# A change to a kernel

A Trainium2 kernel in raw Bass. Each change is traced through the code before it is run; then its result is given, and at the end why.

## The inputs

From the reference program:

~~~python
D_MODEL = 2048
BATCH = 1
SEQ = 128
DEPTH = 1
DEC_BATCH = 1
DEC_SEQ = 512
PAST_LEN = 128
GRID_W = 64
DN_HEADS = 8
DN_DK = 128
DN_DV = 128
DN_CONV = 5
ML_HEADS = 4
ML_DK = 128
ML_DV = 256
CHUNK = 64
N_EXPERTS = 16
EC_CAPACITY = 2
D_EXPERT = 1024
N_MOD = 6
EPS = 1e-6
DN_QK = DN_HEADS * DN_DK
DN_V = DN_HEADS * DN_DV
ML_QK = ML_HEADS * ML_DK
ML_V = ML_HEADS * ML_DV
DN_CONV_CH = 2 * DN_QK + DN_V
IN_SIZES = (DN_QK, DN_QK, DN_V, DN_V, 2 * DN_HEADS, 2 * DN_HEADS,
            ML_QK, ML_QK, ML_V, ML_V, 2 * ML_HEADS, 2 * ML_HEADS,
            D_MODEL, D_MODEL)
D_IN = sum(IN_SIZES)
kernel_name = 'hybrid_deltanet_mlstm_ec_diffusion_step'
_drawn_inputs = setup_inputs
def setup_inputs(seed: int = 0) -> dict:
    key = jax.random.key(seed)
    ks = iter(jax.random.split(key, 40))
    f32 = jnp.float32
    D = D_MODEL
    def nrm(shape, scale):
        return jax.random.normal(next(ks), shape, f32) * scale
    def gain(shape):
        return 1.0 + nrm(shape, 0.02)
    dt = jnp.exp(jax.random.uniform(next(ks), (DEPTH, 2, DN_HEADS), f32, -6.9, -2.3))
    a_init = jax.random.uniform(next(ks), (DEPTH, 2, DN_HEADS), f32, 1.0, 16.0)
    f_bias = jax.random.uniform(next(ks), (DEPTH, 2, ML_HEADS), f32, 3.0, 6.0)
    return {
        'x_prompt': nrm((BATCH, SEQ, D), 1.0),
        'x_sample': nrm((DEC_BATCH, DEC_SEQ, D), 1.0),
        'state_dn': nrm((DEC_BATCH, DEPTH, 2, DN_HEADS, DN_DK, DN_DV), 0.1),
        'state_ml_c': nrm((DEC_BATCH, DEPTH, 2, ML_HEADS, ML_DK, ML_DV), 0.1),
        'state_ml_n': nrm((DEC_BATCH, DEPTH, 2, ML_HEADS, ML_DK), 0.1),
        'state_ml_m': nrm((DEC_BATCH, DEPTH, 2, ML_HEADS), 0.5),
        'c': nrm((DEC_BATCH, D), 1.0),
        'c_ctx': nrm((D,), 1.0),
        'w_mod': nrm((DEPTH, D, N_MOD * D), 0.5 * D ** -0.5),
        'b_mod': nrm((DEPTH, N_MOD * D), 0.02),
        'pre1_gain': gain((DEPTH, D)),
        'w_in': nrm((DEPTH, D, D_IN), D ** -0.5),
        'b_in': nrm((DEPTH, D_IN), 0.02),
        'dn_conv_w': nrm((DEPTH, DN_CONV, DN_CONV_CH), DN_CONV ** -0.5),
        'dn_a_log': jnp.log(a_init),
        'dn_dt_bias': dt + jnp.log(-jnp.expm1(-dt)),
        'dn_onorm': gain((DEPTH, DN_DV)),
        'ml_i_bias': nrm((DEPTH, 2, ML_HEADS), 0.1),
        'ml_f_bias': f_bias,
        'ml_onorm': gain((DEPTH, ML_HEADS, ML_DV)),
        'w_up_a': nrm((DEPTH, DN_V, D), DN_V ** -0.5),
        'w_up_b': nrm((DEPTH, ML_V, D), ML_V ** -0.5),
        'w_out': nrm((DEPTH, D, D), D ** -0.5),
        'post1_gain': gain((DEPTH, D)),
        'pre2_gain': gain((DEPTH, D)),
        'w_router': nrm((DEPTH, D, N_EXPERTS), D ** -0.5),
        'w_gate': nrm((DEPTH, N_EXPERTS, D, D_EXPERT), D ** -0.5),
        'w_up': nrm((DEPTH, N_EXPERTS, D, D_EXPERT), D ** -0.5),
        'w_down': nrm((DEPTH, N_EXPERTS, D_EXPERT, D), D_EXPERT ** -0.5),
        'post2_gain': gain((DEPTH, D)),
    }
def setup_inputs(seed=0):
    import zlib
    import numpy as np
    out = dict(_drawn_inputs(seed))
    spreads = {}
    factors = {'state_ml_c': 2.963,
     'state_ml_n': 4.22,
     'state_ml_m': 2.889,
     'ml_onorm': 4.866,
     'post1_gain': 3.479,
     'post2_gain': 8.0}
    for name, (base, spread) in spreads.items():
        noise = np.random.default_rng([zlib.crc32(name.encode()), seed]).standard_normal(out[name].shape)
        drawn = base * np.exp(spread * noise) if base else spread * noise
        out[name] = jnp.asarray(drawn.astype(out[name].dtype))
    for name, factor in factors.items():
        out[name] = (out[name] * factor).astype(out[name].dtype)
    return out
~~~

## The kernel

This version passes the check below. Parts that the changes do not touch are left out, as marked.

~~~python
from contextlib import ExitStack
import numpy as np
import concourse.bass as bass
from concourse import mybir
ALU = mybir.AluOpType
ACT = mybir.ActivationFunctionType
F32 = mybir.dt.float32
F32R = mybir.dt.float32r
BF16 = mybir.dt.bfloat16
U32 = mybir.dt.uint32
AX = mybir.AxisListType
P = 128
D = 2048
KT = D // P
NP_TOK, NS_TOK = 128, 512
T = NP_TOK + NS_TOK
TT = T // P
GRID_W = 64
ROWS = NS_TOK // GRID_W
H_DN, H_ML, DV_ML = 8, 4, 256
N_EXP, F_EXP = 16, 1024
EXP_SLOTS, EXP_AHEAD = 8, 4
CAP_P, CAP_S = 2 * NP_TOK // N_EXP, 2 * NS_TOK // N_EXP
# ... lines 24 to 28 left out
QK_TILES, V_TILES, PERM_TILES, RASTER_TILES = 16, 8, 16, 48
# ... lines 30 to 52 left out
def wait(eng, sem, value):
    if not (isinstance(value, int) and value == 0):
        eng.wait_ge(sem, value)
class Bank:
    def __init__(self, tensor, filled, emptied, fills):
        self.t, self.filled, self.emptied = tensor, filled, emptied
        self.order = {f: n for n, f in enumerate(fills)}
# ... lines 60 to 68 left out
        self.sem = sem
# ... lines 70 to 86 left out
def col(ap3, t, a, b):
    n = ap3.shape[2]
    return ap3.rearrange("p t n -> p (t n)")[:, bass.ds(t * n + a, b - a)]
# ... lines 90 to 106 left out
HI_SLOTS = 3
# ... lines 108 to 119 left out
FRONT_PLACE = {load: place for place, load in enumerate(FRONT_LOADS)}
def part_number(p, j):
    return 7 * p + j
def phase_front(nc, k):
    def overlay(stack, specs):
        return [stack.enter_context(nc.sbuf_tensor(n, shape, dt)) for n, shape, dt in specs]
    QUARTER = [P, HALF_K, P]
    TOKENS = [P, HALF_K, HALF_T]
    with ExitStack() as mem:
        def sb(name, shape, dt=F32):
            return mem.enter_context(nc.sbuf_tensor(name, shape, dt))
# ... lines 131 to 143 left out
        PARTS = ("x0", "x1", "x2", "x3", "b21", "b12", "b11")
# ... lines 145 to 172 left out
        CV = T + 4
        S_RAW, S_CV = NP_TOK + 6, NP_TOK + 4
        CUT = CHUNKS[0][1] - NP_TOK
# ... lines 176 to 186 left out
        s = {n: k.sem(n) for n in ("chan_in", "const_in", "rowp_in", "cond_ready", "rows_zeroed", "x_rooted", "x_normed",
                                   "x_turned", "mod_used", "mod_copied", "mod_turned", "mod_stored", "a1_ready",
                                   "h_affine", "h_high", "h_low", "win_high", "win_low", "proj_summed", "evac", "conv",
# ... lines 190 to 192 left out
                                   "part_summed", "p1_copied", "out_made", "slot_in", "gated_out")}
        k.rows_out, k.last_stored = k.sem("rows_out"), k.sem("last_stored")
        vec_rows = rows[:, 0:P]
        landed = [k.sem(f"front_landed{b}") for b in range(FRONT_SLOTS)]
# ... lines 197 to 209 stand in the diff
        def columns_of(rows_ap, r0, r1):
            return rows_ap[:, NP_TOK:T].rearrange("p (c r) -> p r c", r=ROWS)[:, r0:r1, :]
        def grid(src):
            return src.rearrange("p (r c) -> p r c", c=GRID_W)
        with nc.Block() as block:
            @block.sync
            def _(sp):
                sp.dma_start(k.chan[:], k.d_chan).then_inc(s["chan_in"], 16)
                sp.dma_start(k.const[:], k.d_const).then_inc(s["const_in"], 16)
                for place, (kind, n) in enumerate(FRONT_LOADS):
                    slot = place % FRONT_SLOTS
                    if place >= FRONT_SLOTS:
                        old, m = FRONT_LOADS[place - FRONT_SLOTS]
                        sp.wait_ge(s["mod_used" if old == "mod" else "win_low"], m + 1)
# ... lines 224 to 236 left out
                sp.wait_ge(s["win_low"], N_CLASSIC - 2)
                load_part(0, T3, "b12_in")
                sp.wait_ge(s["win_low"], N_CLASSIC - 1)
                load_part(0, B11, "b11_in")
                sp.wait_ge(s["win_low"], N_CLASSIC)
# ... lines 242 to 260 left out
            def _(pool):
                pool.memset(rows[:], 0.0)
                pool.drain().then_inc(s["rows_zeroed"], 1)
                for kk in range(KT):
                    pool.wait_ge(s["h_affine"], kk + 1)
                    pool.tensor_copy(k.h_hi[:, :, kk, :], h32[kk % 2][:].rearrange("p (r t) -> p r t", r=2)
                                     ).then_inc(s["h_high"], 1)
                for n in range(N_TILES - 2):
                    p = (n - PAIR_TILE) // 2
                    if n < QK_TILES:
# ... lines 271 to 288 left out
            def _(pe):
# ... lines 290 to 309 left out
                        pe.wait_ge(s["mod_stored"], g)
                    for u in range(4):
                        mm = pe.transpose(mod_turn(g)[:, u * P:(u + 1) * P], rows[:, u * P:(u + 1) * P], k.ident)
                    mm.then_inc(s["mod_turned"], 1)
# ... lines 314 to 321 stand in the diff
                    hi, lo = w_hi[1 - b], w_lo[1 - b]
                    for wt, hs in ((hi, (k.h_hi, k.h_lo)), (lo, (k.h_hi,))):
                        for h in hs:
                            for c in range(2):
                                mm = pe.matmul(bank[b][c][:, 0:HALF_T], wt[:, kk, :], h[:, c, kk, :],
                                               start=(kk == 0 and wt is hi and h is k.h_hi),
                                               stop=(kk == KT - 1 and wt is lo))
                    return mm
                def first_products(kk):
                    pe.wait_ge(s["h_low"], kk + 1)
# ... lines 332 to 342 stand in the diff
                    n = i * 4 + (base + u)
                    pe.wait_ge(s["sq"], n + 1)
                    pe.wait_ge(s["root"], n + 1)
                    pe.matmul(k.bank[4][:], k.ones, sq[:, NP_TOK:T], start=True, stop=True)
                    pe.matmul(k.bank[5][:, 0:P], k.ones, sq[:, 0:NP_TOK], start=True, stop=True
                              ).then_inc(s["ones"], 1)
                def part_products(p, j):
                    m = part_number(p, j)
                    pe.wait_ge(s["part_low"], m + 1)
                    hi, lo = part_hi[m % HI_SLOTS], part_lo(p, j)
                    left_hi, left_lo = left[j]
                    for kk in range(HALF_K):
                        for x, (w, a) in enumerate(((hi[:, kk, :], left_hi), (hi[:, kk, :], left_lo),
                                                    (lo[:, kk, :], left_hi))):
# ... lines 357 to 370 left out
                pe.wait_ge(s["win_low"], 1)
                for q in range(KT + 13, 2 * KT):
                    first_products(2 * (q - KT - 13))
                    first_products(2 * (q - KT - 13) + 1)
                    mod_chunk(q)
# ... lines 376 to 391 stand in the diff
                    project(0, 0, o)
                    if o == T_MLQ + 1:
                        pe.wait_ge(s["gates_read"], 1)
                        pe.wait_ge(s["mod_stored"], 2)
# ... lines 396 to 439 left out
            def _(act):
# ... lines 441 to 459 left out
                        cp = act.activation(rows[32 * j:32 * j + 2, :], mod_sum(g)[32 * j:32 * j + 2, :], ACT.Copy)
                    cp.then_inc(s["mod_copied"], 1)
                def affine(kk):
# ... lines 463 to 469 stand in the diff
                    op.then_inc(s["h_affine"], 1)
                def high(o):
                    place = FRONT_PLACE["win", o]
# ... lines 473 to 475 left out
                def to_raw(n):
# ... lines 477 to 479 left out
                    act.activation(raw[b][:, 2:2 + NP_TOK], bank[b][0][:, 0:P], ACT.Identity, bias=bias(n))
# ... lines 481 to 483 left out
                def silu(n, out):
                    act.wait_ge(s["conv"], n + 3)
                    act.activation(out[:, 0:NP_TOK], cv[:, 0:NP_TOK], ACT.Silu)
                    act.activation(out[:, NP_TOK:T], cv[:, S_CV:S_CV + NS_TOK], ACT.Silu).then_inc(s["silu"], 1)
                def roots(n):
# ... lines 489 to 491 left out
                    act.activation(rt[:, 0:NP_TOK], k.bank[5][:, 0:P], ACT.Sqrt, bias=bi, scale=sc)
                    act.activation(rt[:, NP_TOK:T], k.bank[4][:], ACT.Sqrt, bias=bi, scale=sc
# ... lines 494 to 509 left out
                for n in range(1, QK_TILES):
# ... lines 511 to 514 left out
                for n in range(QK_TILES, T_MLQ):
                    to_raw(n)
                    high(n + 2)
                    if n == QK_TILES:
# ... lines 519 to 521 left out
                def to_columns(out, banks, b, r0=0, r1=P):
                    out = out[r0:r1, NP_TOK:T].rearrange("p (c r) -> p r c", r=ROWS)
                    cut = CUT // GRID_W
                    for dst, src in ((out[:, 0:cut, :], banks[0][r0:r1, P:P + CUT]),
                                     (out[:, cut:ROWS, :], banks[1][r0:r1, 0:NS_TOK - CUT])):
                        ev = act.activation(dst, grid(src), ACT.Identity, bias=b)
# ... lines 528 to 530 left out
                act.activation(gm[:, 0:NP_TOK], gate_banks[0][0:48, 0:P], ACT.Identity, bias=bias(GATE_TILE)[0:48])
                act.activation(gm[0:32, NP_TOK:NP_TOK + CUT], gate_banks[0][0:32, P:P + CUT], ACT.Identity,
                               bias=bias(GATE_TILE)[0:32])
                act.activation(gm[0:32, NP_TOK + CUT:T], gate_banks[1][0:32, 0:NS_TOK - CUT], ACT.Identity,
# ... lines 535 to 538 left out
                def s_high(i, out, src):
                    act.wait_ge(s["s_sum"], i + 1)
                    act.activation(out, src, ACT.Copy).then_inc(s["s_high"], 1)
# ... lines 542 to 550 left out
                for o in range(T_MLQ + 1, N_CLASSIC):
# ... lines 552 to 554 left out
                    act.activation(ob[n % 2][:, 0:NP_TOK], bank[b][0][:, 0:P], ACT.Identity, bias=bias(n))
# ... lines 556 to 594 left out
            def _(dve):
# ... lines 596 to 604 left out
                def store_mod(g):
                    dve.wait_ge(s["mod_turned"], g + 1)
                    src = mod_turn(g)[:].rearrange("p (u j c) -> p u j c", u=4, j=4)
                    for part_ in (0, 1) if g < 2 else (g,):
                        j0, jn, m0 = (2 * part_, 2, part_ * KT + 8 * g) if g < 2 else (0, 4, part_ * KT)
                        add = dve.tensor_tensor(
                            k.modT[:, m0:m0 + 4 * jn, :].rearrange("p (j u) c -> p u j c", j=jn),
                            src[:, :, j0:j0 + jn, 0:2],
                            k.chan[:, V_BMOD + m0:V_BMOD + m0 + 4 * jn].rearrange("p (j u) -> p u j", j=jn).unsqueeze(3)
                            .to_broadcast([P, 4, jn, 2]), ALU.add)
                    add.then_inc(s["mod_stored"], 1)
                def first_gain(g):
                    dve.drain()
                    for c in range(2):
                        op = dve.scalar_tensor_tensor(
                            out=k.a1[:, 8 * g:8 * g + 8, c], in0=k.modT[:, KT + 8 * g:KT + 8 * g + 8, c], scalar=1.0,
                            in1=k.chan[:, V_PRE1 + 8 * g:V_PRE1 + 8 * g + 8], op0=ALU.add, op1=ALU.mult)
                    dve.drain().then_inc(s["a1_ready"], 1)
                def h_low(kk):
                    dve.wait_ge(s["h_high"], kk + 1)
                    dve.tensor_tensor(k.h_lo[:, :, kk, :], h32[kk % 2][:].rearrange("p (r t) -> p r t", r=2),
                                      k.h_hi[:, :, kk, :].bitcast(F32), ALU.subtract).then_inc(s["h_low"], 1)
                def low(o):
                    dve.wait_ge(s["win_high"], o + 1)
                    dve.tensor_tensor(w_lo[1 - o % 2][:].rearrange("p k n -> p (k n)"),
                                      ring[FRONT_PLACE["win", o] % FRONT_SLOTS][:],
                                      w_hi[1 - o % 2][:].rearrange("p k n -> p (k n)").bitcast(F32), ALU.subtract
                                      ).then_inc(s["win_low"], 1)
                def convolve(n):
                    dve.wait_ge(s["evac"], n + 3)
                    dve.wait_ge(s["silu"], n + 1)
                    for j in range(5):
                        tap = k.chan[:, V_CONV + 5 * n + j:V_CONV + 5 * n + j + 1]
                        src = raw[n % 2][:, j:j + CV]
                        if j == 0:
                            dve.tensor_scalar(cv[:], src, tap, None, ALU.mult)
                        else:
                            last = dve.scalar_tensor_tensor(out=cv[:], in0=src, scalar=tap, in1=cv[:],
                                                            op0=ALU.mult, op1=ALU.add)
# ... lines 644 to 659 left out
                for kk in range(KT // 2):
                    h_low(kk)
# ... lines 662 to 665 left out
                for kk in range(KT // 2, KT):
                    h_low(kk)
# ... lines 668 to 673 left out
                for n in range(1, QK_TILES):
# ... lines 675 to 678 left out
                for n in range(QK_TILES, T_MLQ):
                    convolve(n)
                    low(n + 2)
                    if n == QK_TILES:
# ... lines 683 to 688 left out
                def s_low(i, lo, hi, src):
                    dve.wait_ge(s["s_high"], i + 1)
                    dve.tensor_tensor(lo, src, full(hi), ALU.subtract).then_inc(s["s_low"], 1)
# ... lines 692 to 717 left out
                combine(s1, full(a_hi[1][0]), full(a_hi[1][1]), ALU.add)
                combine(s1, s1, full(a_lo[1][0]), ALU.add)
                combine(s1, s1, full(a_lo[1][1]), ALU.add).then_inc(s["s_sum"], 1)
# ... lines 721 to 726 left out
                combine(s3_sum[:], s3_sum[:], full(a_lo[0][0]), ALU.add)
# ... lines 728 to 743 left out
                def add_out(out, src, b, other):
                    return dve.scalar_tensor_tensor(out=out, in0=src, scalar=b, in1=other, op0=ALU.add, op1=ALU.add)
                for p in range(N_PAIRS):
# ... lines 747 to 754 left out
                    if p == 0:
                        combine(s4_sum, s4_sum, full(s2_lo[:]), ALU.subtract)
                        combine(s4_sum, s4_sum, full(a_lo[0][1]), ALU.add).then_inc(s["s_sum"], 1)
# ... lines 758 to 800 left out
                    dve.tensor_tensor(c21, shaped(bank_c[:, 0:HALF_T]), c21, ALU.add).then_inc(s["out_made"], 1)
# ... lines 802 to 828 left out
def phase_deltanet(nc, k):
    with ExitStack() as mem:
        def sb(name, shape):
            return mem.enter_context(nc.sbuf_tensor(name, shape, F32))
# ... lines 833 to 841 left out
        S = [[sb(f"S{'ps'[x]}{q}", [P, 4, P]) for q in range(4)] for x in range(2)]
# ... lines 843 to 871 left out
        with nc.Block() as block:
# ... lines 873 to 901 left out
            def _(pool):
# ... lines 903 to 907 left out
                def diagonals(step, tiles, _):
                    for q, d, h0 in QUADS:
                        if not isinstance(step, int):
                            A[q].wait_filled(pool, step + -1, "G")
                        c = d * 8 + h0
                        pool.tensor_tensor(dg[q][:], all_heads(k.ident), per_head(col(k.G[:], tiles[d], c, c + 4), P),
# ... lines 914 to 922 left out
            def _(pe):
                def fill(bank, step, name, args, width=P):
                    bank.wait_free(pe, step, name)
                    for h in range(4):
                        terms = args(h)
                        for n, (lhs, rhs) in enumerate(terms):
# ... lines 929 to 931 left out
                def turn(bank, step, name, src):
                    bank.wait_free(pe, step, name)
                    for h in range(4):
                        mm = pe.transpose(bank.t[:, h * P:(h + 1) * P], src(h), k.ident)
                    mm.then_inc(bank.filled, 1)
                def body(step, tiles, x):
# ... lines 938 to 957 left out
                    for n, s in enumerate(LEVELS[1:], 1):
# ... lines 959 to 988 left out
                for d, lhs in enumerate((k.tri[0], k.tri[1], k.ones)):
# ... lines 990 to 994 left out
            def _(act):
# ... lines 996 to 1007 left out
                def body(step, tiles, x):
# ... lines 1009 to 1013 left out
                    for q, d, h0 in QUADS:
                        A[q].wait_filled(act, step, "G")
                        for h in range(4):
                            c = d * 8 + h0 + h
                            ex = act.activation(DT[q][:, h, :], A[q].t[:, h * P:(h + 1) * P], ACT.Exp,
                                                bias=col(k.nG[:], tiles[d], c, c + 1))
                        ex.then_inc(A[q].emptied, 1)
                    for n, s in enumerate(LEVELS[1:], 1):
# ... lines 1022 to 1034 left out
                    for q, d, h0 in QUADS:
                        A[q].wait_filled(act, step, "P")
                        for h in range(4):
                            c = d * 8 + h0 + h
                            act.activation(vn[q][:, h, :], A[q].t[:, h * P:(h + 1) * P], ACT.Copy,
                                           scale=col(k.beta[:], tiles[d], c, c + 1))
                            ex = act.activation(vs[q][:, h, :], A[q].t[:, h * P:(h + 1) * P], ACT.Copy,
                                                scale=col(k.bw[:], tiles[d], c, c + 1))
# ... lines 1043 to 1045 left out
            def _(dve):
                dve.tensor_tensor(x24[:, :, 0:16], k.gates[:, :, 16:32], all_heads(k.rowp[:, R_DT:R_DT + 16], TT),
                                  ALU.add)
# ... lines 1049 to 1056 left out
                dve.tensor_tensor(k.ci[:], k.gates[:, :, 32:40], all_heads(k.rowp[:, R_IB:R_IB + 8], TT), ALU.add)
                dve.wait_ge(ba, 1)
                dve.scalar_tensor_tensor(out=gg[:], in0=x24[:], scalar=0.0, in1=l24[:], op0=ALU.max, op1=ALU.add)
# ... lines 1060 to 1086 left out
                def body(step, tiles, x):
# ... lines 1088 to 1093 left out
                    for q, d, h0 in QUADS:
                        A[q].wait_filled(dve, step, "KK")
                        A[q].wait_emptied(dve, step, "G")
                        for h in range(4):
                            c = d * 8 + h0 + h
                            op = dve.scalar_tensor_tensor(
                                out=NT[q // 2][:, 1 - d, h, :], in0=A[q].t[:, h * P:(h + 1) * P],
                                scalar=col(k.beta[:], tiles[d], c, c + 1), in1=DT[q][:, h, :],
# ... lines 1102 to 1106 left out
                    for n, s in enumerate(LEVELS):
# ... lines 1108 to 1123 left out
                    for q, d, h0 in QUADS:
# ... lines 1125 to 1127 left out
                        for h in range(4):
                            c = d * 8 + h0 + h
                            o = col(k.o_dn[:], tiles[d], (h0 + h) * P, (h0 + h + 1) * P)
                            op = dve.scalar_tensor_tensor(out=o, in0=B[q].t[:, h * P:(h + 1) * P],
                                                          scalar=col(k.eG[:], tiles[d], c, c + 1), in1=o,
                                                          op0=ALU.mult, op1=ALU.add)
# ... lines 1134 to 1137 left out
                        for h in range(4):
                            c = d * 8 + h0 + h
                            op = dve.scalar_tensor_tensor(out=R[q][:, h, :], in0=A[q].t[:, h * P:(h + 1) * P],
                                                          scalar=col(k.neg_eG[:], tiles[d], c, c + 1),
                                                          in1=vtok[q][:, h, :], op0=ALU.mult, op1=ALU.add)
                        op.then_inc(A[q].emptied, 1)
                    dve.drain()
                    for q, d, h0 in QUADS:
# ... lines 1146 to 1148 left out
                        o = col(k.o_dn[:], tiles[d], h0 * P, (h0 + 4) * P)
                        dve.tensor_tensor(o, o, A[q].t[:], ALU.add).then_inc(A[q].emptied, 1)
                        B[q].wait_filled(dve, step, "S")
                        for h in range(4):
                            c = d * 8 + h0 + h
                            op = dve.scalar_tensor_tensor(out=S[x][q][:, h, :], in0=S[x][q][:, h, :],
                                                          scalar=col(k.eT[:], tiles[d], c, c + 1),
                                                          in1=B[q].t[:, h * P:(h + 1) * P], op0=ALU.mult, op1=ALU.add)
# ... lines 1157 to 1163 left out
def phase_mlstm(nc, k):
    DA = DV_ML + 1
    with ExitStack() as mem:
        def sb(name, shape):
            return mem.enter_context(nc.sbuf_tensor(name, shape, F32))
# ... lines 1169 to 1173 left out
        nu = dirs("numerator", [P, 4, DA])
        S = [dirs(f"C{'ps'[x]}", [P, 4, DA]) for x in range(2)]
        m = [dirs(f"m{'ps'[x]}", [P, 4]) for x in range(2)]
        M, nM, mx, nMl, inter, enm, carry, wS, rden, bM = (
            dirs(n, [P, 4]) for n in ("M", "negM", "maxC", "negMend", "inter", "exp_neg_m", "carry", "wend",
                                      "rden", "bM"))
        bank = [{f: Bank(k.bank[4 * d + n], k.sem(f"ml{f}_filled{d}"), k.sem(f"ml{f}_emptied{d}"), M_FILLS[f])
                 for n, f in enumerate("ABCD")} for d in range(2)]
        landed2 = [[k.sem(f"ml_landed{b}_{d}") for d in range(2)] for b in range(2)]
# ... lines 1183 to 1188 stand in the diff
        def steps(eng, body):
            body(0, (0, 0), 0, 0, 1)
            with eng.Fori(0, (TT - 1) // 2) as i:
                body(i * 2 + 1, (i * 2 + 1, i * -2 + (TT - 1)), 1, 1, i + 1)
                body(i * 2 + 2, (i * 2 + 2, i * -2 + (TT - 2)), 1, 0, i + 2)
        def gate(t3, tiles, d, h=None):
            a, b = (4 * d, 4 * d + 4) if h is None else (4 * d + h, 4 * d + h + 1)
            return col(t3[:], tiles[d], a, b)
        with nc.Block() as block:
            @block.sync
            def _(sp):
# ... lines 1200 to 1205 left out
                for d in range(2):
                    sp.dma_start(S[1][d][:, :, 0:DV_ML], k.d_smc[d].rearrange("h p n -> p h n")).then_inc(state_in, 16)
                    for h in range(4):
                        sp.dma_start(S[1][d][:, h, DV_ML:DA], k.d_smn[d, h:h + 1, :].rearrange("a p -> p a")
# ... lines 1210 to 1220 left out
                for d in range(2):
                    sp.dma_start(k.o_smc[d].rearrange("h p n -> p h n"), S[0][d][:, :, 0:DV_ML]).then_inc(state_out, 16)
                    for h in range(4):
                        sp.dma_start(k.o_smn[d, h:h + 1, :].rearrange("a p -> p a"), S[0][d][:, h, DV_ML:DA]
# ... lines 1225 to 1228 left out
            def _(pool):
# ... lines 1230 to 1234 left out
                pool.memset(k.o_ml[:], 0.0)
                pool.drain().then_inc(o_zeroed, 1)
                def body(step, tiles, x, buf, loads):
                    for d in range(2):
                        if not isinstance(step, int):
# ... lines 1240 to 1244 left out
            def _(pe):
                pe.wait_ge(s[0]["ready"], 1)
                def body(step, tiles, x, buf, loads):
                    staged = staged2[buf]
                    for d in range(2):
# ... lines 1250 to 1255 left out
                        for n, f in enumerate("BC"):
# ... lines 1257 to 1302 left out
            def _(act):
                act.wait_ge(s[0]["ready"], 1)
                def body(step, tiles, x, buf, loads):
                    for d in range(2):
                        b = bank[d]
                        b["A"].wait_filled(act, step, "kT")
                        if not isinstance(step, int):
                            act.wait_ge(s[d]["kw"], step)
                        act.activation(ktok[d][:], h4(b["A"].t[:]), ACT.Copy).then_inc(b["A"].emptied, 1)
                        for n, f in enumerate("BC"):
                            b[f].wait_filled(act, step, ("v01", "v23")[n])
                            act.activation(vtok[d][:, 2 * n:2 * n + 2, 0:DV_ML],
                                           b[f].t[:].rearrange("p (h n) -> p h n", h=2), ACT.Copy
                                           ).then_inc(b[f].emptied, 1)
                    for d in range(2):
                        b = bank[d]
                        b["D"].wait_filled(act, step, "Mbc")
                        if not isinstance(step, int):
# ... lines 1321 to 1328 left out
                        for t4 in (inter, enm, carry, wS):
                            act.activation(t4[d][:], t4[d][:], ACT.Exp)
                        act.drain().then_inc(s[d]["scalars"], 1)
                    for h in range(4):
# ... lines 1333 to 1338 stand in the diff
                        act.activation(square[:, h, :], col(k.o_dn[:], tiles[0], h * P, (h + 1) * P), ACT.Square,
                                       accum_out=col(k.dn_ms[:], tiles[0], h, h + 1))
                steps(act, body)
                act.drain()
                act.activation(k.dn_rs[:], k.dn_ms[:], ACT.Sqrt, bias=k.eps, scale=1.0 / P).then_inc(dn_rooted, 1)
            @block.vector
            def _(dve):
                dve.wait_ge(s[0]["ready"], 1)
                for d in range(2):
# ... lines 1348 to 1362 stand in the diff
                        b["D"].wait_filled(dve, step, "Cbc")
                        dve.tensor_reduce(mx[d][:], h4(b["D"].t[:]), AX.X, ALU.max).then_inc(b["D"].emptied, 1)
                        dve.drain()
                        dve.tensor_tensor(M[d][:], mx[d][:], m[x][d][:], ALU.max)
                        dve.drain()
                        dve.tensor_scalar(nM[d][:], M[d][:], -1.0, None, ALU.mult)
                        dve.tensor_tensor(inter[d][:], m[x][d][:], M[d][:], ALU.subtract)
                        dve.tensor_tensor(bM[d][:], M[d][:], gate(k.b_ml, tiles, d), ALU.add)
                        dve.drain()
                        dve.tensor_scalar(enm[d][:], bM[d][:], -1.0, None, ALU.mult)
# ... lines 1373 to 1379 stand in the diff
                        dve.tensor_tensor(carry[d][:], m[x][d][:], nMl[d][:], ALU.add)
                        dve.tensor_tensor(wS[d][:], gate(k.ci, tiles, d), nMl[d][:], ALU.add)
                        dve.drain().then_inc(s[d]["expo"], 1)
                        dve.tensor_tensor(m[x][d][:], gate(k.b_tot, tiles, d), nMl[d][:], ALU.subtract)
# ... lines 1384 to 1389 stand in the diff
                        dve.tensor_scalar(wS[d][:], wS[d][:], K_SCALE, None, ALU.mult)
                        dve.drain()
                        dve.tensor_tensor(kw[d][:], ktok[d][:], per_head(wS[d][:], P), ALU.mult
                                          ).then_inc(s[d]["kw"], 1)
                    for h in range(4):
                        for d in range(2):
# ... lines 1396 to 1399 left out
                            dve.tensor_tensor(nu[d][:, h, :], nu[d][:, h, :], b[fp].t[:, 0:DA], ALU.add
                                              ).then_inc(b[fp].emptied, 1)
                    for h in range(4):
                        for d in range(2):
                            f = bank[d]["BC"[h % 2]]
                            f.wait_filled(dve, step, f"S{h}")
                            dve.scalar_tensor_tensor(out=S[x][d][:, h, :], in0=S[x][d][:, h, :],
                                                     scalar=carry[d][:, h:h + 1], in1=f.t[:, 0:DA],
                                                     op0=ALU.mult, op1=ALU.add).then_inc(f.emptied, 1)
# ... lines 1409 to 1411 left out
                    for d in range(2):
                        dve.tensor_tensor(rden[d][:].unsqueeze(2), nu[d][:, :, DV_ML:DA], nu[d][:, :, DV_ML:DA], ALU.mult)
                        dve.tensor_scalar(mx[d][:].unsqueeze(2), nu[d][:, :, DV_ML:DA], -1.0, None, ALU.mult)
                    dve.drain()
                    for d in range(2):
                        dve.tensor_tensor(rden[d][:].unsqueeze(2), nu[d][:, :, DV_ML:DA], mx[d][:].unsqueeze(2), ALU.max)
                    dve.drain()
                    for d in range(2):
                        dve.tensor_tensor(rden[d][:], rden[d][:], enm[d][:], ALU.max)
                    dve.drain()
                    for d in range(2):
                        dve.reciprocal(rden[d][:], rden[d][:])
# ... lines 1424 to 1430 stand in the diff
    with ExitStack() as mem:
        def sb(name, shape):
            return mem.enter_context(nc.sbuf_tensor(name, shape, F32))
        square = k.ybT.rearrange("p k t -> p (k t)").rearrange("p (t h n) -> p t h n", t=TT, h=H_ML)
# ... lines 1435 to 1443 left out
        with nc.Block() as block:
# ... lines 1445 to 1457 left out
            def _(act):
                for t in range(TT):
                    for h in range(H_ML):
                        act.activation(square[:, t, h, :], k.o_ml[:, t, h * DV_ML:(h + 1) * DV_ML], ACT.Square,
                                       accum_out=ml_ms[:, t, h:h + 1])
                act.drain()
                act.activation(ml_rs[:], ml_ms[:], ACT.Sqrt, bias=k.eps, scale=1.0 / DV_ML).then_inc(ml_rooted, 1)
# ... lines 1465 to 1468 left out
                for t in range(TT):
                    for h in range(H_ML):
                        v = k.o_ml[:, t, h * DV_ML:(h + 1) * DV_ML]
# ... lines 1472 to 1474 left out
            def _(dve):
# ... lines 1476 to 1478 left out
                def gate(b, t):
                    y, g = ((k.yaT, k.z_gate), (k.ybT, k.mo_gate))[b]
                    for half in range(2):
                        dve.wait_ge(turned, 2 * TT * b + 2 * t + half + 1)
                        src, cs = h4(bank(b, t, half)[:]), slice(4 * half, 4 * half + 4)
                        if b == 1 and t > 0:
                            w0, wn = (t - 1) * (P // ROWS), P // ROWS
                            for j in range(4):
                                def raster(a):
                                    return a[:, 4 * half + j, NP_TOK:T].rearrange("p (r c) -> p c r", r=ROWS)[
                                        :, w0:w0 + wn, :]
                                op = dve.tensor_tensor(raster(y), src[:, j, :].rearrange("p (c r) -> p c r", r=ROWS),
                                                       raster(g), ALU.mult)
                        else:
                            tokens = slice(t * P, (t + 1) * P)
                            op = dve.tensor_tensor(y[:, cs, tokens], src, g[:, cs, tokens], ALU.mult)
# ... lines 1495 to 1507 left out
            def _(pe):
                for b, (o, scaled) in enumerate(((k.o_dn, dn_scaled), (k.o_ml, ml_scaled))):
# ... lines 1510 to 1521 left out
PARTS = ((0, 3 * P), (3 * P, T))
# ... lines 1523 to 1527 left out
def phase_merge(nc, k):
    def overlay(stack, specs):
        return [stack.enter_context(nc.sbuf_tensor(n, shape, dt)) for n, shape, dt in specs]
    with ExitStack() as mem:
# ... lines 1532 to 1582 left out
        with nc.Block() as block:
# ... lines 1584 to 1595 left out
            def _(pool):
                pool.memset(zero[:], 0.0)
                pool.drain()
                for n in range(FIRST_TILES):
                    if n >= 2:
                        pool.wait_ge(s["read"], n - 1)
                    for j, t0 in enumerate((T_GA, T_GB)):
# ... lines 1603 to 1627 left out
            def _(pe):
                def merge_tile(n):
# ... lines 1630 to 1634 left out
                    for kk in range(KT):
# ... lines 1636 to 1638 left out
                        for wt, ys in ((wh, (y_hi, y_lo)), (wl, (y_hi,))):
                            for yy in ys:
                                for c, (lo, hi) in enumerate(PARTS):
                                    mm = pe.matmul(banks[c][:, 0:hi - lo], wt[:, kk, :], yy[c][:, kk, :],
# ... lines 1643 to 1647 left out
                def out_tile(n):
# ... lines 1649 to 1652 left out
                    for i, t in enumerate(GROUPS[part]):
# ... lines 1654 to 1657 left out
                        for j in range(4):
# ... lines 1659 to 1661 left out
                            hi, lo = y_hi[part][:, kk, i * P:(i + 1) * P], y_lo[part][:, kk, i * P:(i + 1) * P]
                            pe.matmul(out, hi, wh[:, j, :], start=(kk == 0), stop=False)
                            pe.matmul(out, hi, wl[:, j, :], start=False, stop=False)
                            mm = pe.matmul(out, lo, wh[:, j, :], start=False, stop=(kk == KT - 1))
# ... lines 1666 to 1722 left out
            def _(act):
# ... lines 1724 to 1728 left out
                def split(kk, part):
                    lo, hi = PARTS[part]
# ... lines 1731 to 1823 left out
            def _(dve):
# ... lines 1825 to 1828 left out
                def split(kk, part):
                    lo, hi = PARTS[part]
                    return dve.tensor_tensor(y_lo[part][:, kk, :], y[:, kk, lo:hi], y_hi[part][:, kk, :].bitcast(F32),
                                             ALU.subtract)
                def merge(n):
# ... lines 1834 to 1842 left out
                    dve.tensor_tensor(y[:, n, :], gated[0][:], gated[1][:], ALU.add).then_inc(s["merged"], 1)
                    dve.drain()
                def means(group):
                    a, b = GROUPS[group][0], GROUPS[group][-1] + 1
                    dve.wait_ge(s["evicted"], 12 if group == 0 else N_FILLS)
                    dve.tensor_reduce(mean[:, a:b], ssq[:, a:b, :], AX.X, ALU.add).then_inc(s["meaned"], 1)
# ... lines 1849 to 1859 left out
                def add_x(t):
                    dve.wait_ge(x_in[t % 2], 16 * (t // 2 + 1))
                    dve.tensor_tensor(xb[t % 2][:], xb[t % 2][:], y2[:, t, :], ALU.add).then_inc(s["x1_done"], 1)
# ... lines 1863 to 1970 left out
def load_expert_tile(k, sp, n):
    e, j = divmod(n, EXP_TILES)
    if j < GU_TILES:
        half, which, part = j // 8, j // 4 % 2, j % 4
        src = (k.d_wgate, k.d_wup_e)[which][e * 8 + 4 * half + part]
    else:
        c, half = DOWN_ORDER[j - GU_TILES]
        src = k.d_wdown[e * 8 + 2 * c + half]
    sp.dma_start(k.expert_ring[:, n % EXP_SLOTS], src.rearrange("p k n -> p (k n)")
                 ).then_inc(k.expert_landed[n % EXP_SLOTS], 16)
def phase_experts(nc, k):
    NSLOT, NSPLIT = EXP_SLOTS, EXP_AHEAD
    FT = F_EXP // P
    HALF = 512
    ALL = N_EXP * EXP_TILES
    with ExitStack() as mem:
        def sb(name, shape, dt=F32):
            return mem.enter_context(nc.sbuf_tensor(name, shape, dt))
        w, landed = k.expert_ring, k.expert_landed
        with ExitStack() as early:
            places = [early.enter_context(nc.sbuf_tensor(n, [P, 4, HALF], F32R)) for n in (
# ... lines 1992 to 2018 left out
        with nc.Block() as block:
# ... lines 2020 to 2039 left out
            def _(pool):
# ... lines 2041 to 2046 left out
                for e in range(N_EXP):
# ... lines 2048 to 2053 left out
                    pool.indirect_dma_start(k.d_y[:, :], bass.IndirectOffsetOnAxis(ap=k.idx[:, e:e + 1], axis=0),
                                            ye[e % 2][:], None, compute_op=ALU.add).then_inc(s["scattered"], 16)
                pool.wait_ge(s["scattered"], 16 * N_EXP)
            @block.tensor
            def _(pe):
# ... lines 2059 to 2076 left out
                def three(out, a_hi, a_lo, n, q, first, last):
                    hi, lo = w_hi[n][:, q, :], w_lo[n][:, q, :]
# ... lines 2079 to 2179 left out
            def _(dve):
# ... lines 2181 to 2226 left out
                def finish(t, parts):
# ... lines 2228 to 2230 left out
                    for cs in parts:
                        dve.scalar_tensor_tensor(out=x1[:, t, cs], in0=gained(t)[:, cs], scalar=rstd[:, t:t + 1],
                                                 in1=x1[:, t, cs], op0=ALU.mult, op1=ALU.add).then_inc(added, 1)
# ... lines 2234 to 2240 left out
def build(nc, ins, outs):
    with ExitStack() as ctx:
# ... lines 2243 to 2250 left out
        def sb(stack, name, shape, dt=F32):
            return stack.enter_context(nc.sbuf_tensor(name, shape, dt))
# ... lines 2253 to 2255 left out
        k.bank = [ctx.enter_context(nc.psum_tensor(f"bank{b}", [P, 512], F32)) for b in range(8)]
# ... lines 2257 to 2287 left out
            k.o_ml = sb(front, "o_ml", [P, TT, 1024])
# ... lines 2289 to 2321 left out
    kk, n = w.shape
# ... lines 2323 to 2328 left out
    e, kk, n = w.shape
# ... lines 2330 to 2382 left out
~~~

## The check

Each version is built for the chip and then run in the instruction-level simulator with its race detector on. The run must end, and the outputs must be finite and agree with the reference within bounds. A version can fail by a data race, a semaphore race, a deadlock, NaN or inf, wrong values, a read of memory that it has not written, or a refusal by the build. The simulator fills memory that was never written with NaN and refuses most reads of bytes that still belong to an earlier tile.

## Change 1, to the kernel above

~~~diff
--- before.py
+++ after.py
@@ -197,13 +197,13 @@
         x_landed = [k.sem(f"x_landed{t}") for t in range(TT)]
         stored = k.proj_stored = [k.sem(f"proj_stored{b}") for b in range(2)]
         bank = [[k.bank[2 * b], k.bank[2 * b + 1]] for b in range(2)]
-        x_sample, x_prompt = k.bank[4:6], k.bank[6:8]
+        x_sample, x_prompt = k.bank[4:6], k.bank[6]
         bank_a, bank_c, bank_d, bank_b = k.bank[2], k.bank[3], k.bank[0], k.bank[1]
         part_bank = {B11: bank_a, T3: bank_c, T1: bank_d, T2: bank_b, B21: bank_a, T4: bank_c, B22: bank_d}
         def mod_sum(g):
-            return k.bank[3 * g] if g < 2 else k.bank[7 - 2 * (g % 2)]
+            return k.bank[7 * g] if g < 2 else k.bank[7 - 2 * (g % 2)]
         def mod_turn(g):
-            return k.bank[2] if g < 2 else k.bank[6]
+            return k.bank[2 + 5 * g] if g < 2 else k.bank[6]
         def wait_landed(eng, place):
             eng.wait_ge(landed[place % FRONT_SLOTS], 16 * (place // FRONT_SLOTS + 1))
         GROUP_END = {(KT * (g + 1) - EARLY_MODS - 1) // len(MOD_AFTER): g for g in range(2, MOD_GROUPS)}
@@ -314,8 +314,10 @@
                 def turn_x(kk):
                     if kk >= 2:
                         pe.wait_ge(s["h_affine"], kk - 1)
-                    for t in range(TT):
-                        out = x_prompt[kk % 2][:, 0:P] if t == 0 else x_sample[kk % 2][:, (t - 1) * P:t * P]
+                    for t in (*range(1, TT), 0):
+                        if t == 0 and kk >= 1:
+                            pe.wait_ge(s["h_affine"], kk)
+                        out = x_prompt[:, 0:P] if t == 0 else x_sample[kk % 2][:, (t - 1) * P:t * P]
                         mm = pe.transpose(out, x_tok[:, t, kk * P:(kk + 1) * P], k.ident)
                     mm.then_inc(s["x_turned"], 1)
                 def products(b, kk):
@@ -332,11 +334,14 @@
                     mm = products(0, kk)
                     if kk == KT - 1:
                         mm.then_inc(s["proj_summed"], 1)
-                def project(i, per, base):
+                def second_products(kk):
+                    pe.wait_ge(s["h_low"], kk + 1)
+                    products(1, kk)
+                def project(i, per, base, kk0=0):
                     o = i * per + base
                     pe.wait_ge(s["win_low"], o + 1)
                     pe.wait_ge(s["evac"], o + 1)
-                    for kk in range(KT):
+                    for kk in range(kk0, KT):
                         mm = products(base % 2, kk)
                     mm.then_inc(s["proj_summed"], 1)
                 def sum_squares(i, base, u):
@@ -376,16 +381,21 @@
                 first_products(6)
                 first_products(7)
                 turn_mod(1)
+                pe.wait_ge(s["win_low"], 2)
                 for kk in range(KT // 2, KT):
                     turn_x(kk)
                     if kk >= KT // 2 + 2:
                         first_products(kk - 2)
+                    second_products(kk - KT // 2)
                 for kk in range(KT - 2, KT):
                     first_products(kk)
-                with pe.Fori(0, QK_TILES // 4) as i:
+                for u in range(4):
+                    project(0, 4, 1 + u, KT // 2 if u == 0 else 0)
+                    sum_squares(0, 0, u)
+                with pe.Fori(0, QK_TILES // 4 - 1) as i:
                     for u in range(4):
-                        project(i, 4, 1 + u)
-                        sum_squares(i, 0, u)
+                        project(i + 1, 4, 1 + u)
+                        sum_squares(i + 1, 0, u)
                 for o in range(QK_TILES + 1, N_CLASSIC):
                     if 17 <= o < 25:
                         mod_chunk(2 * KT + o - 17)
@@ -463,7 +473,7 @@
                     act.wait_ge(s["x_turned"], kk + 1)
                     if kk >= 2:
                         act.wait_ge(s["h_low"], kk - 1)
-                    for c, (src, lo, hi) in enumerate(((x_prompt[kk % 2][:, 0:P], 0, NP_TOK),
+                    for c, (src, lo, hi) in enumerate(((x_prompt[:, 0:P], 0, NP_TOK),
                                                        (x_sample[kk % 2][:], NP_TOK, T))):
                         op = act.activation(h32[kk % 2][:, lo:hi], src, ACT.Identity,
                                             bias=k.modT[:, kk, c:c + 1], scale=k.a1[:, kk, c:c + 1])
@@ -1183,6 +1193,7 @@
         sems = ("ready", "dgC", "dgM", "max", "expo", "scalars", "kw", "nu", "den")
         s = [{n: k.sem(f"ml_{n}{d}") for n in sems} for d in range(2)]
         state_in, state_out, prompt_done = k.sem("ml_state_in"), k.sem("ml_state_out"), k.sem("ml_prompt_done")
+        o_added = [k.sem(f"ml_o_added{d}") for d in range(2)]
         o_zeroed, gates_in, dn_rooted = k.sem("ml_o_zeroed"), k.sem("bo_gates_in"), k.sem("dn_rooted")
         square = sb("dn_square", [P, H_DN, P])
         END = (P - 1, 0)
@@ -1333,6 +1344,8 @@
                         for d in range(2):
                             fq = "BC"[h % 2]
                             bank[d][fq].wait_filled(act, step, f"NQ{h}")
+                            if h == 0 and not isinstance(step, int):
+                                act.wait_ge(o_added[d], step)
                             act.activation(nu[d][:, h, :], bank[d][fq].t[:, 0:DA], ACT.Copy,
                                            scale=inter[d][:, h:h + 1]).then_inc(bank[d][fq].emptied, 1)
                     for h in range(H_DN):
@@ -1348,15 +1361,14 @@
                     dve.tensor_copy(m[1][d][:], k.rowp[:, R_M0 + 4 * d:R_M0 + 4 * d + 4])
                 dve.drain()
                 places = [(step, (TT - step) % TT) for step in range(TT)]
-                def outputs(step):
+                def outputs(step, d):
                     if step == 0:
                         dve.wait_ge(o_zeroed, 1)
-                    for d in range(2):
-                        for h in range(4):
-                            o = col(k.o_ml[:], places[step][d], h * DV_ML, (h + 1) * DV_ML)
-                            dve.scalar_tensor_tensor(out=o, in0=nu[d][:, h, 0:DV_ML], scalar=rden[d][:, h:h + 1],
-                                                     in1=o, op0=ALU.mult, op1=ALU.add)
-                        dve.drain()
+                    for h in range(4):
+                        o = col(k.o_ml[:], places[step][d], h * DV_ML, (h + 1) * DV_ML)
+                        dve.scalar_tensor_tensor(out=o, in0=nu[d][:, h, 0:DV_ML], scalar=rden[d][:, h:h + 1],
+                                                 in1=o, op0=ALU.mult, op1=ALU.add)
+                    dve.drain().then_inc(o_added[d], 1)
                 def body(step, tiles, x):
                     for d in range(2):
                         b = bank[d]
@@ -1373,7 +1385,7 @@
                         dve.tensor_tensor(dgM[d][:], all_heads(k.ident), per_head(nM[d][:], P), ALU.mult
                                           ).then_inc(s[d]["dgM"], 1)
                     if step > 0:
-                        outputs(step - 1)
+                        outputs(step - 1, 0)
                     for d in range(2):
                         b = bank[d]
                         b["D"].wait_emptied(dve, step, "Mbc")
@@ -1384,6 +1396,8 @@
                         b["A"].wait_filled(dve, step, "QK")
                         dve.scalar_tensor_tensor(out=PT[d][:], in0=h4(b["A"].t[:]), scalar=K_SCALE, in1=ET[d][:],
                                                  op0=ALU.mult, op1=ALU.mult).then_inc(b["A"].emptied, 1)
+                    if step > 0:
+                        outputs(step - 1, 1)
                     for d in range(2):
                         dve.wait_ge(s[d]["scalars"], step + 1)
                         bank[d]["A"].wait_emptied(dve, step, "kT")
@@ -1424,7 +1438,8 @@
                     dve.drain()
                 for step in range(TT):
                     body(step, places[step], min(step, 1))
-                outputs(TT - 1)
+                for d in range(2):
+                    outputs(TT - 1, d)
                 dve.wait_ge(dn_rooted, 1)
                 dve.reciprocal(k.dn_rs[:], k.dn_rs[:])
 def phase_branch_outputs(nc, k):
~~~

### Trace

1. The hunks, in order.
- Front names: `x_prompt` shrinks from banks 6 and 7 to bank 6. `mod_sum(1)` moves from bank 3 to 7. `mod_turn(1)` moves from bank 2 to 7. Group 0 keeps banks 0 and 2.
- `turn_x`: sample tiles 1 to 4 come first, then tile 0 behind `h_affine >= kk`.
- PE helpers: new `second_products`; `project` gains `kk0`.
- PE main order: a wait `win_low >= 2`, `second_products(0..7)` inside the kk 8..15 loop, four unrolled projects with `sum_squares`, and a `Fori` of 3 trips at `i + 1`.
- `affine`: reads the single `x_prompt`.
- mLSTM: new `o_added[0..1]`; an ACT wait before the first `nu[d]` write; `outputs(step, d)` split, d=0 in the old place and d=1 after PT; two final calls.

2. Can the single prompt bank be overwritten while ACT reads it? `affine(kk)` waits `x_turned >= kk+1` and increments `h_affine` on its last operation, which follows the prompt operation on strict-FIFO ACT. At kk=1 PE waits `h_affine >= 1`, so affine(0) has finished with bank 6. At kk=8 it waits for 8, so affine(7) is done; at kk=15 for 15. Sample banks 4/5 alternate and keep `h_affine >= kk-1`. The tile-0 transpose is now last and carries `x_turned`; matmuls complete in program order, so all five are covered. No PE/ACT collision in bank 6.

3. Does that wait form a cycle? affine(kk-1) needs `x_turned >= kk`, supplied by turn_x(kk-1), and `h_low >= kk-2`. h_low(kk-3) needs h_high(kk-3), which Pool makes from affine(kk-3). In steady state nothing needs turn_x(kk). The start is different: affine(0) reads `k.a1` and `k.modT`, which come from `turn_mod(0)`. If turn_x(1) were issued before turn_mod(0), PE would stop. Those calls lie in the left-out lines 357 to 370, so this point is not decided by printed text.

4. Bank 7 in group 1: `mod_sum(1)` accumulates there and nothing else uses it now, since `x_prompt` is bank 6. ACT copies its rows into `rows` and increments `mod_copied`. `turn_mod(1)` transposes `rows`, so its input exists only after that copy, and the same dependence frees bank 7 for the transposed output. The wait itself is in an omitted line (290 to 309); as the `rows` dependence already needed it, the new aliasing asks for no other count. The sum is dead once copied.

5. Who writes bank 7 next? `mod_sum(2)` is `k.bank[7]`, first at o=17. Its predecessor reader is `store_mod(1)` on DVE. That store feeds `first_gain(1)`, which drains and raises `a1_ready`; the second half of `a1` scales affine(8) and later. PE waits `h_low >= 9` in first_products(8), and the omitted DVE lines between the two `h_low` loops are where the second gain must fall for affine(8) to have its scale. With the data dependence honoured, store_mod(1) precedes o=17 by far. Bank 6, later `mod_turn(2)`, was last read as `x_prompt` by affine(15), which h_low(15) covers.

6. Banks 2 and 3 for `second_products`: `bank[1]` is banks 2, 3. Bank 2 held `mod_turn(0)`. The visible wait `pe.wait_ge(s["mod_stored"], g)` in turn_mod(1) with g=1 requires store_mod(0), hence the read of bank 2 is over. Bank 3 no longer holds a mod sum. Had `mod_turn(1)` stayed in bank 2, products would meet store_mod(1); the move removes that.

7. Operands: `products(1, kk)` uses `w_hi[0]`, `w_lo[0]`. For o=1, low writes `w_lo[1 - o % 2]` = `w_lo[0]`, matching. `win_low >= 2` covers both, as low(1) waits win_high 2. `second_products(j)` runs j=0..7 and waits `h_low >= j+1`. At kk=8 j=0: start is true once per c, clearing each of banks 2 and 3. At kk=15 j=7. Then `project(0, 4, 1, 8)` does kk=8..15 and stops at 15; each kk appears once. In between PE writes banks 0, 1, 4, 5, 6, so the written bits of 2 and 3 stay.

8. `evac`: project waits o+1 = 2 at o=1, while convolve(n) takes n+3 as "tile n evacuated". Count 2 therefore precedes tile 0's evacuation, meaning bank[1] had no earlier tile. Moving products before this wait bypasses nothing real. Overwriting `w_hi[0]` belongs to tile 3; `proj_summed` for tile 1 still comes only at the end of project(1).

9. Can `win_low >= 2` deadlock? PE waits there before turn_x(8). All 32 early mod chunks are already issued, so ring slots held by `mod_used` free up. ACT high(1) and DVE low(1) must stand before affine(8) and h_low(8) on their queues. If either stood after, ACT would await `x_turned >= 9` while PE awaits win_low: a hang. The printed loops show `high(n + 2)` and `low(n + 2)` for later tiles, so tile 1 was split before the n=0 stage, yet its exact place is in omitted lines 494 to 509 and 644 to 673. Two `w_hi` buffers allow an early split. Not decided by printed text.

10. Unrolled part: u=0..3 gives o=1,2,3,4 and n=0..3. The Fori i=0 gives o=5..8 and n=4..7; middle i=1 gives o=9..12; last i=2 gives o=13..16, n=12..15. Total is 16, and the next Python loop starts at 17. Parity `base % 2` is unchanged, because 4 is even.

11. mLSTM WAR on `nu`. DVE outputs(s-1, d) reads `nu[d]`; ACT at step s writes it. For d=0 the read still precedes `expo`, and also carries o_added[0]. For d=1 it now follows PT, so expo no longer orders it; ACT waits `o_added[1] >= step`. Step 1: outputs(0,1) gives count 1. Step 4: outputs(3,1) gives 4. Only steps from the Fori take the wait; step 0 is int and has no predecessor. The increment sits on a drain, which the Trainium skill's PSUM page accepts as completion, after all four operations.

12. Cycle there? DVE before outputs(s-1,1) needs QK in A and ET from ACT. The ACT body places D exponentials and scalars before the nu copies. NQ products come after and DVE waits for them after `kw`. No loop closes. PE's `NQ` order is unaffected by the new wait except through B and C emptying, which DVE needs only later.

13. Does anything overwrite `rden[1]` or `nu[1]` before the delayed read? DVE rewrites `rden` only at the body end, and its `nu` adds come after `kw`; `mx` and `enm` are not read by outputs. `o_ml` order remains d0 then d1 per step, each followed by a drain: at step 0 both touch tile 0, drained between. The final loop supplies outputs(4,0) and (4,1). At step 0 both calls wait `o_zeroed`. Two more semaphores are used; the total cannot be formed.

14. Weighing. The riskiest new access is ACT's write of `nu[1]`, closed by `act.wait_ge(o_added[d], step)`; the bank 7, 2 and 3 reuse closes too. What remains is a possible hang from the early `win_low >= 2` or from turn_x(1), both resting on unseen placement. The bank moves fit exactly the needs of the new order, and no printed line shows a fault. The forecast is a pass, with deadlock as the main alternative.

Verdict before the run: it passes the check (chance of passing: 75 in 100).

### Result

The version passed the check.

## Why change 1 passed

A near version failed with a data race:

~~~text
PsumBankConflict: PSUM bank conflict (core 0): Activation READ(bank6) and the earlier PE WRITE(bank6) both use PSUM bank 6, partitions 0-31, and nothing orders them: the earlier instruction is PE instruction #94 and engine Activation is only synchronized with PE instructions through #89.
Prior Instruction I-927 :  PE Matmult out=[dt.float32@bank6_set+128:[[512, 128], [1, 128]]] in=[dt.float32@const_set:[[1664, 128], [1, 128]], dt.float32@x_tok_set+128:[[10240, 128], [1, 128]]] start_tensor_calc=True stop_tensor_calc=True is_transpose=True tile_size=(128, 128) tile_position=(0, 0) 
[cut]
~~~

From that version to this one:

~~~diff
--- before.py
+++ after.py
@@ -198,5 +198,5 @@
         stored = k.proj_stored = [k.sem(f"proj_stored{b}") for b in range(2)]
         bank = [[k.bank[2 * b], k.bank[2 * b + 1]] for b in range(2)]
-        x_sample, x_prompt = k.bank[4:6], [k.bank[6][:, P * b:P * (b + 1)] for b in range(2)]
+        x_sample, x_prompt = k.bank[4:6], k.bank[6]
         bank_a, bank_c, bank_d, bank_b = k.bank[2], k.bank[3], k.bank[0], k.bank[1]
         part_bank = {B11: bank_a, T3: bank_c, T1: bank_d, T2: bank_b, B21: bank_a, T4: bank_c, B22: bank_d}
@@ -315,6 +315,8 @@
                     if kk >= 2:
                         pe.wait_ge(s["h_affine"], kk - 1)
-                    for t in range(TT):
-                        out = x_prompt[kk % 2] if t == 0 else x_sample[kk % 2][:, (t - 1) * P:t * P]
+                    for t in (*range(1, TT), 0):
+                        if t == 0 and kk >= 1:
+                            pe.wait_ge(s["h_affine"], kk)
+                        out = x_prompt[:, 0:P] if t == 0 else x_sample[kk % 2][:, (t - 1) * P:t * P]
                         mm = pe.transpose(out, x_tok[:, t, kk * P:(kk + 1) * P], k.ident)
                     mm.then_inc(s["x_turned"], 1)
@@ -472,5 +474,5 @@
                     if kk >= 2:
                         act.wait_ge(s["h_low"], kk - 1)
-                    for c, (src, lo, hi) in enumerate(((x_prompt[kk % 2], 0, NP_TOK),
+                    for c, (src, lo, hi) in enumerate(((x_prompt[:, 0:P], 0, NP_TOK),
                                                        (x_sample[kk % 2][:], NP_TOK, T))):
                         op = act.activation(h32[kk % 2][:, lo:hi], src, ACT.Identity,
~~~

The easiest break is PSUM bank 6. All prompt transposes go there, and ACT's `affine` may still have to read the previous `kk` from it. Two lines keep it right: `if t == 0 and kk >= 1:` and `pe.wait_ge(s["h_affine"], kk)`. `affine(kk - 1)` raises `h_affine` to `kk` on its last operation, after its prompt read on the same in-order ACT queue. Tile 0 comes last, so the sample transposes can go ahead in the other bank of `k.bank[4:6]`.

The near version gave each parity its own 128 columns of bank 6 and kept only `pe.wait_ge(s["h_affine"], kk - 1)`. That protects the bytes, since columns of one parity are reused two steps later, but not the bank. The message shows PE instruction #94, a transpose into `bank6_set+128` (the odd half), against an Activation read of bank 6, with Activation synchronized with PE only through #89. The read is likely `affine` of the preceding even `kk`; the message does not print that instruction. The deciding rule is in the message and also in the Trainium skill's PSUM page: two engines on one bank and quadrant collide even at disjoint columns. The passing order removes that overlap.

Another new reuse, `nu[1]`, is held by `act.wait_ge(o_added[d], step)`. No run of a version without that wait is shown.

On a chip. No chip run of this version is shown, and a pass in the simulator leaves that open.

The trace in hindsight. The forecast was right. Step 2 decided it: at `kk` = 1, 8 and 15 PE waits for `h_affine` 1, 8 and 15, so each earlier prompt read of bank 6 is over. Step 14 ranked `nu[1]` as the riskiest access, while the near run broke in bank 6, which step 2 had already closed. Steps 3 and 9 left two possible hangs to omitted lines: `turn_x(1)` against `turn_mod(0)`, and the place of tile 1's weight split against `win_low >= 2`. The pass shows that neither hangs in the simulator. Steps 4 and 5 rested partly on omitted waits for bank 7; the pass shows no conflict there in the simulator.

To carry over. When double buffers are packed into one PSUM bank and quadrant, check that every PE write to that bank and quadrant waits for the other engine's latest read of any column in it, not only the last read of the same columns.
